# A change to a kernel

A Trainium2 kernel in raw Bass. Each change is traced through the code before it is run; then its result is given, and at the end why.

## The inputs

From the reference program:

~~~python
D_MODEL = 1024
BATCH = 1
SEQ = 256
DEPTH = 1
CHUNK = 64
D_CONV = D_MODEL
CONV_WIDTH = 31
SSM_EXPAND = 2
D_INNER = SSM_EXPAND * D_MODEL
HEAD_DIM = 64
N_SSM_HEADS = D_INNER // HEAD_DIM
D_STATE = 128
N_GROUPS = 4
SSM_CONV_WIDTH = 4
D_XBC = D_INNER + 2 * N_GROUPS * D_STATE
D_FF = ((8 * D_MODEL // 3 + 255) // 256) * 256
IN_COLS = 2 * D_CONV + D_INNER + D_XBC + N_SSM_HEADS + 2 * D_MODEL
NORM_EPS = 1e-6
LN_EPS = 1e-5
DEPTH_2 = 2
N_MIXERS = 2
A_HEADS = 8
A_DK = 128
A_DV = 128
A_CONV = 5
A_W = A_HEADS * A_DK
A_VW = A_HEADS * A_DV
A_CONV_CH = 2 * A_W + A_VW
A_IN = 2 * A_W + 2 * A_VW + 4 * A_HEADS
B_HEADS = 4
B_DK = 128
B_DV = 256
B_RANK = 16
B_TAU = 16.0
B_KW = B_HEADS * B_DK
B_VW = B_HEADS * B_DV
B_IN = 2 * B_KW + 2 * B_VW + 2 * B_RANK
D_FF_2 = 4 * D_MODEL
DEEPNORM_ALPHA = (2 * DEPTH_2) ** 0.25
DEEPNORM_BETA = (8 * DEPTH_2) ** -0.25
RMS_EPS = 1e-6
N_A_LAYERS = (DEPTH_2 + 1) // 2
N_B_LAYERS = DEPTH_2 // 2
F32 = jnp.float32
def setup_inputs(seed=0):
    out = dict(first_inputs(seed))
    for name, value in second_inputs(seed + 1).items():
        if name != "x":
            out[name + "_2"] = value
    return out
def setup_inputs(seed=0):
    import zlib
    import numpy as np
    out = dict(_drawn_inputs(seed))
    spreads = {}
    factors = {'b_ada_mix': 5.066,
     'conv_dw_b': 8.0,
     'conv_ln_w': 3.951,
     'conv_ln_b': 8.0,
     'ssm_conv_b': 8.0,
     'd_skip': 8.0,
     'ssm_norm_w': 2.867,
     'b_ada_ffn': 4.08,
     'a_norm_g_2': 8.0,
     'b_gate_b_2': 5.967,
     'b_norm_g_2': 8.0}
    for name, (base, spread) in spreads.items():
        noise = np.random.default_rng([zlib.crc32(name.encode()), seed]).standard_normal(out[name].shape)
        drawn = base * np.exp(spread * noise) if base else spread * noise
        out[name] = __import__('jax').numpy.asarray(drawn.astype(out[name].dtype))
    for name, factor in factors.items():
        out[name] = (out[name] * factor).astype(out[name].dtype)
    return out
~~~

## The kernel

This version passes the check below. Parts that the changes do not touch are left out, as marked.

~~~python
import math
from contextlib import ExitStack
import concourse.bass as bass
from concourse import mybir
F32 = mybir.dt.float32
F32R = mybir.dt.float32r
I32 = mybir.dt.int32
ALU = mybir.AluOpType
ACT = mybir.ActivationFunctionType
P = 128
T = 256
NT = T // P
D = 1024
DT = D // P
KT = 8
COLS = 256
D_INNER = 2048
NH = 32
NG = 4
D_FF = 2816
FF_T = D_FF // P
FF_CHUNKS = [6, 6, 5, 5]
D_FF2 = 4096
CW = 31
SW = 4
AW = 5
A_HEADS = 8
B_HEADS = 4
RMS_EPS = 1e-6
LN_EPS = 1e-5
ALPHA = (2 * 2) ** 0.25
def ds(a, n):
    return bass.ds(a, n)
class Chain:
    def __init__(self, eng, sem):
        self.eng, self.sem, self.n, self.off = eng, sem, 0, 0
    def link(self, ins):
        self.tick(ins)
        self.wait()
    def tick(self, ins):
        ins.then_inc(self.sem, 1)
        self.n += 1
    def wait(self, back=0):
        self.eng.wait_ge(self.sem, self.n - back + self.off)
    def loop(self, j, per, times):
        self.start, self.per, self.times = self.n, per, times
        self.off = j * per
    def done(self):
        assert self.n - self.start == self.per, (self.n - self.start, self.per)
        self.n, self.off = self.start + self.per * self.times, 0
class Section:
    def __init__(self, name, src, nb, kts=(KT,), lo="vector"):
        self.name, self.src, self.nb, self.kts = name, src, nb, list(kts)
        self.lo = lo
        self.step = 1
        self.chunks = len(self.kts)
def program(nc, a, out):
    def cols(w, c0, kt=KT):
        v = w.rearrange("(k p) c -> p k c", p=P)
        return lambda b: v[:, 0:kt, ds(b * COLS + c0, COLS)]
    def pairs(w, c0, c1):
        v = w.rearrange("(k p) c -> p k c", p=P)
        return lambda j, which: v[:, :, ds(j * COLS + (c1 if which else c0), COLS)]
# ... lines 64 to 66 left out
    OFF_Z, OFF_XBC = 2 * D, 2 * D + D_INNER
    OFF_DT = OFF_XBC + D_INNER + 2 * NG * P
    OFF_G = OFF_DT + NH
    A_QKV, A_Z = 3 * D, 3 * D
    A_BA = A_Z + D
    B_QK, B_V, B_R = D, D, 2 * D
    B_GL = 3 * D
    SECS = [
# ... lines 75 to 96 left out
    SEC = {s.name: s for s in SECS}
    ADA_FIRST = [("w_ada_mix", b) for b in range(8)]
    ADA_REST = [("w_ada_mix", b) for b in range(8, 12)] + [("w_ada_ffn", b) for b in range(12)]
    order = [("ada", n) for n in range(len(ADA_FIRST))]
    w = t = o = 0
    before = None
    for s in SECS:
        s.step = 2 if s.name in ("conv_out", "ssm_out", "w_out") else 1
        s.g0, s.w0, s.t0, s.o0 = len(order), w, t, o
        s.ahead = before is not None and before.lo == s.lo
# ... lines 107 to 109 left out
            order.append(("w", w + b))
            if s.step == 2:
                order.append(("ada", sum(k == "ada" for k, _ in order)))
        w, t, o = w + s.nb, t + 2 * s.nb, o + 2 * s.nb // s.chunks
        before = s
    before.next = None
    ADA_AT = [i for i, (k, _) in enumerate(order) if k == "ada"]
    assert len(ADA_AT) == len(ADA_FIRST) + len(ADA_REST)
    def kt_of(s, u):
        return s.kts[u % s.chunks]
    def over_blocks(eng, s, body, chain=None, per=0):
        turns = (s.nb - 1) // 4
        if turns:
            with eng.Fori(0, turns) as j:
                if chain:
                    chain.loop(j, per, turns)
                for u in range(4):
                    body(4 * j + u, u, False, j)
                if chain:
                    chain.done()
        for b in range(4 * turns, s.nb):
            body(b, b % 4, b == s.nb - 1, turns)
    with ExitStack() as ctx:
        TILE = T * 4
        base = (nc.sbuf_base + 63) // 64 * 64
        def at(name, tile, shape, dt=F32):
            return nc.alloc_sbuf_tensor_at(name, shape, dt, offset=base + int(tile * TILE))
        def psum(name, shape):
            return ctx.enter_context(nc.psum_tensor(name, shape, F32))
        def sem(name):
            return ctx.enter_context(nc.semaphore(name))
        raw = at("raw", 0, [P, 4, KT, COLS])
        whi = at("whi", 32, [P, 4, KT, P], F32R)
        wlo = at("wlo", 48, [P, 4, KT, P], F32R)
        X = at("X", 64, [P, DT, T])
        H = at("H", 72, [P, DT, T])
        HH = at("HH", 80, [P, DT, T], F32R)
        HL = at("HL", 88, [P, DT, T], F32R)
# ... lines 148 to 154 left out
        SM = 105
        small_at = [0]
        def small(name, n, dt=F32):
            ap = at(name, SM + small_at[0] / 256, [P, n], dt)
            small_at[0] += (n + 7) // 8 * 8
            assert small_at[0] <= 3 * 256
            return ap
# ... lines 162 to 168 left out
        AR = 108
        def ar(name, tile, shape, dt=F32):
            return at(name, AR + tile, shape, dt)
        UP = ar("UP", 0, [P, DT, T + CW - 1])
        UH = ar("UH", 0, [P, DT, T], F32R)
        ACC = ar("ACC", 9, [P, DT, T])
        UL = ar("UL", 9, [P, DT, T], F32R)
        XP = ar("XP", 17, [P, 4, T + SW - 1])
        XBC = ar("XBC", 22, [P, 24, T])
        Z = ar("Z", 46, [P, 16, T])
        YL = ar("YL", 46, [P, 16, T], F32R)
        G = ar("G", 62, [P, 16, T])
        CB = ar("CB", 78, [P, NG, 3 * P])
        LS = ar("LS", 84, [P, 2, 3 * P])
        ES = ar("ES", 87, [P, 2, 3 * P])
        XD = ar("XD", 90, [P, 2, NT, 64])
        XT = at("XT", 72, [P, 2, NT, 512])
        YSQ = at("YSQ", 80, [P, 16, T])
        YH = at("YH", 80, [P, 16, T], F32R)
        PRW = ar("PRW", 78, [P, 6, P])
        XIN = ar("XIN", 22, [P, NT, D])
        ADA = ar("ADA", 30, [P, 2 * D])
        MOD = ar("MOD", 95, [P, 48])
        NR = ar("NR", 96, [P, 2, T])
        HIDH = ar("HIDH", 0, [P, 32, T], F32R)
        HIDL = ar("HIDL", 32, [P, 32, T], F32R)
        TMP = ar("TMP", 64, [P, 4, T])
        TMQ = ar("TMQ", 68, [P, 4, T])
        acc = psum("acc", [P, 4, 512])
        pm = psum("pm", [P, 4, 512])
        landed = [sem(f"landed{i}") for i in range(4)]
        raw_used = sem("raw_used")
        ada_used = sem("ada_used")
        hi_ready = sem("hi_ready")
        w_used = sem("w_used")
        acc_free = sem("acc_free")
# ... lines 205 to 211 left out
        n_xc, n_mean, n_sq, n_sum, n_std, n_t, n_hh, n_hl = (sem(f"norm_{k}") for k in
                                                   ("xc", "mean", "sq", "sum", "std", "t", "hh", "hl"))
        ln_ok, full_ok, conv_ok, o_ok = sem("ln_ok"), sem("full_ok"), sem("conv_ok"), sem("o_ok")
        evac_a = sem("evac_a")
# ... lines 216 to 220 left out
        def param(name, ap, n):
            prow[name] = sum(r[1] for r in rows)
            rows.append((ap, n))
        def vec(v):
            return v.rearrange("(t p) -> t p", p=P)
# ... lines 226 to 244 left out
        NPAR = sum(n for _, n in rows)
        NPT = -(-NPAR // P)
        assert NPT <= 6
        def pc(name, i, n=1):
            return par[:, ds(i + prow[name], n)]
# ... lines 250 to 257 left out
        def bcast(v, n):
            return bass.AP(tensor=v.tensor, offset=v.offset, ap=[[0, P], [1, n]])
        def ada_src(name, b):
            w = a[name][0].rearrange("(k p) c -> p k c", p=P)
            if b < 8:
                return w[:, b, 0:2 * D]
            return w[:, 2 * (b - 8):2 * (b - 8) + 2, 2 * D:3 * D]
        @block.sync
        def _(sp):
            sp.dma_start(XIN[:], a["x"][0].rearrange("(t p) d -> p t d", p=P)).then_inc(x_in, 16)
            def slot_free(gb, w):
                if not isinstance(gb, int):
                    sp.wait_ge(raw_used, 2 * (w - 3))
                elif gb >= 4:
                    kind, n = order[gb - 4]
                    if kind == "w":
                        sp.wait_ge(raw_used, 2 * (n + 1))
                    else:
                        sp.wait_ge(ada_used, n + 1)
            def load_ada(n):
                name, b = (ADA_FIRST + ADA_REST)[n]
                gb = ADA_AT[n]
                slot_free(gb, None)
                dst = raw[:, gb % 4].rearrange("p k c -> p (k c)")
                if b >= 8:
                    dst = dst.rearrange("p (k c) -> p k c", k=2)
                sp.dma_start(dst, ada_src(name, b)).then_inc(landed[gb % 4], 16)
            for n in range(len(ADA_FIRST)):
                load_ada(n)
            def load(s, b, u, j):
                slot = (s.g0 + s.step * u) % 4
                slot_free(b * s.step + s.g0, b + s.w0)
                k = kt_of(s, u)
                if s.name == "ffn_in":
                    src = s.src(2 * j + u // 2, u % 2)
                elif s.chunks == 1:
                    src = s.src(b)
                else:
                    pair = 2 * j + u // 2 if s.chunks == 2 else j
                    k0 = sum(s.kts[:u % s.chunks])
                    src = s.src.rearrange("(k p) c -> p k c", p=P)[:, k0:k0 + k, ds(pair * COLS, COLS)]
                sp.dma_start(raw[:, slot, 0:k, :], src).then_inc(landed[slot], 16)
                if s.step == 2:
                    load_ada(order[s.g0 + 2 * b + 1][1])
            for n, s in enumerate(SECS):
                if s.name == "ffn_in":
                    sp.wait_ge(raw_used, 2 * s.w0)
                    sp.wait_ge(ada_used, len(ADA_AT))
                over_blocks(sp, s, lambda b, u, last, j, s=s: load(s, b, u, j))
            sp.wait_ge(out_sem, 16 * 2)
        def landed_wait(eng, s, b, u):
            gb = s.g0 + s.step * u
            eng.wait_ge(landed[gb % 4], 16 * (gb // 4 + 1) + 4 * s.step * (b - u))
        def split_hi(act, s, b, u, h):
            k = kt_of(s, u)
            if h == 0:
                landed_wait(act, s, b, u)
            tt = 2 * b + s.t0 + h
            act.wait_ge(w_used, tt + 1)
            act.activation(whi[:, (s.t0 + 2 * u + h) % 4, 0:k], raw[:, (s.g0 + s.step * u) % 4, 0:k, h * P:h * P + P],
                           ACT.Copy).then_inc(hi_ready, 1)
        def split_lo(v, s, b, u, h):
            k = kt_of(s, u)
            slot = (s.t0 + 2 * u + h) % 4
            if h == 0:
                landed_wait(v, s, b, u)
            v.wait_ge(w_used, 2 * b + s.t0 + h + 1)
            v.wait_ge(hi_ready, 2 * b + s.t0 + h + 1)
            v.tensor_tensor(wlo[:, slot, 0:k], raw[:, (s.g0 + s.step * u) % 4, 0:k, h * P:h * P + P],
                            whi[:, slot, 0:k].bitcast(F32), ALU.subtract).then_inc(raw_used, 1)
        def split_section(eng, split, s, evac, chain=None, per=0, extra=None):
            if split and not s.ahead:
                if split is split_lo:
                    eng.wait_ge(raw_used, 2 * s.w0)
                for h in range(2):
                    split(eng, s, 0, 0, h)
            def body(b, u, last, j):
                for h in range(2):
                    if split and not last:
                        split(eng, s, b + 1, u + 1, h)
                    elif split and s.next and s.next.ahead:
                        split(eng, s.next, 0, 0, h)
                if evac and (u + 1) % s.chunks == 0:
                    for h in range(2):
                        evac(b, u, h, j)
                if extra:
                    extra(b)
            over_blocks(eng, s, body, chain, per)
        def tile_done(eng, s, b, h):
            eng.wait_ge(w_used, 2 * b + s.t0 + h + 5)
        def out_slot(s, u, h):
            if s.chunks == 1:
                return (s.o0 + 2 * u + h) % 4
            if s.chunks == 2:
                return (s.o0 + u // 2 * 2 + h) % 4
            return (s.o0 + h) % 4
        def pe_section(pe, s, rhs, tok_major=False, free=None, ready=None):
            pe.wait_ge(acc_free, s.o0 + 4)
            over_blocks(pe, s, pe_block(pe, s, rhs, tok_major, free, ready))
        def pe_block(pe, s, rhs, tok_major=False, free=None, ready=None):
            def body(b, u, last, j, only=(0, 1)):
                k = kt_of(s, u)
                k0 = sum(s.kts[:u % s.chunks])
                first, final = u % s.chunks == 0, (u + 1) % s.chunks == 0
                for h in only:
                    tt = 2 * b + s.t0 + h
                    pe.wait_ge(hi_ready, tt + 1)
                    pe.wait_ge(raw_used, 2 * (b + s.w0) + h + 1)
                    if first:
                        if free:
                            free(b, u, h, j)
                        elif s.chunks == 1:
                            pe.wait_ge(acc_free, 2 * b + s.o0 + h + 1)
                        elif s.chunks == 2:
                            pe.wait_ge(acc_free, 4 * j + s.o0 + u // 2 * 2 + h + 1)
                        else:
                            pe.wait_ge(acc_free, 2 * j + s.o0 + h + 3)
                    slot, q = (s.t0 + 2 * u + h) % 4, out_slot(s, u, h)
                    if tok_major:
                        for tk in range(NT):
                            o_ = acc[:, q, tk * P:tk * P + P]
                            for i in range(k):
                                hh, hl = rhs(i)
                                pe.matmul(o_, hh[:, tk * P:tk * P + P], whi[:, slot, i], start=i == 0, stop=False)
                                pe.matmul(o_, hl[:, tk * P:tk * P + P], whi[:, slot, i], start=False, stop=False)
                                m = pe.matmul(o_, hh[:, tk * P:tk * P + P], wlo[:, slot, i], start=False, stop=i == k - 1)
                    else:
                        for i in range(k):
                            if ready and u == 0 and h == 0:
                                ready(i)
                            hh, hl = rhs(k0 + i)
                            pe.matmul(acc[:, q, 0:T], whi[:, slot, i], hh, start=first and i == 0, stop=False)
                            pe.matmul(acc[:, q, 0:T], whi[:, slot, i], hl, start=False, stop=False)
                            m = pe.matmul(acc[:, q, 0:T], wlo[:, slot, i], hh, start=False, stop=final and i == k - 1)
                    m.then_inc(w_used, 1)
            return body
        def hrhs(k):
            return HH[:, k], HL[:, k]
        def urhs(k):
            return UH[:, k], UL[:, k]
        def yrhs(k):
            return YH[:, k], YL[:, k]
        def hidrhs(k):
            return HIDH[:, k], HIDL[:, k]
        def each(ap, n):
            return bass.AP(tensor=ap.tensor, offset=ap.offset, ap=[ap.ap[0], [0, n], [1, T]])
        norm_list = [("mix", 0, X), ("conv", 1, ACC), ("ffn", 0, X), ("final", 0, X), ("ln1_0", 1, X), ("ln2_0", 1, X),
                     ("ln1_1", 1, X), ("ln2_1", 1, X)]
        NORM = {}
        for n, (name, mean, src) in enumerate(norm_list):
            NORM[name] = (n, mean, sum(m for _, m, _ in norm_list[:n]), src)
        HN = {"mix": 0, "ffn": 1, "final": 2, "gdn": 3, "ln1_0": 4, "ln2_0": 5, "gla": 6, "ln1_1": 7, "ln2_1": 8}
        FULL = {"mix": 0, "final": 1, "ln1_0": 2, "ln2_0": 3, "ln1_1": 4}
        BEFORE = {"ffn": "w_out", "final": "ffn_down", "ln1_0": "a_out", "ln2_0": "mlp2_0", "ln1_1": "b_out",
                  "ln2_1": "mlp2_1"}
        def src_ready(eng, name, k):
            if name == "mix":
                eng.wait_ge(x_ok, k // 2 + 1)
            elif name == "conv":
                eng.wait_ge(conv_ok, 1)
            else:
                eng.wait_ge(acc_free, SEC[BEFORE[name]].o0 + 4 + k + 1)
        def norm_pe(pe, name):
            n, mean, nm, src = NORM[name]
            if mean:
                for k in range(DT):
                    src_ready(pe, name, k)
                    m = pe.matmul(pm[:, 0, 0:T], ones, src[:, k], start=k == 0, stop=k == DT - 1)
                m.then_inc(n_mean, 1)
            sq = SQ[name]
            for k in range(DT):
                pe.wait_ge(n_sq, 8 * n + k + 1)
                m = pe.matmul(pm[:, 1, 0:T], ones, sq[:, k], start=k == 0, stop=k == DT - 1)
            m.then_inc(n_sum, 1)
        def norm_act(act, name, shift, dst=None):
            n, mean, nm, src = NORM[name]
            sq = SQ[name]
            for k in range(DT):
                if mean:
                    act.wait_ge(n_xc, 8 * nm + k + 1)
                else:
                    src_ready(act, name, k)
                act.activation(sq[:, k], src[:, k], ACT.Square).then_inc(n_sq, 1)
            act.wait_ge(n_sum, n + 1)
            inv_sqrt(act, NR[:, 1], pm[:, 1, 0:T], D, 1 if mean else 0, n_std)
            for k in range(DT):
                act.wait_ge(n_t, 8 * n + k + 1)
                if name == "conv":
                    act.activation(H[:, k], sq[:, k], ACT.Silu, bias=shift(k)).then_inc(u_s, 1)
                    act.wait_ge(u_s, k + 1)
                    act.activation(UH[:, k], H[:, k], ACT.Copy).then_inc(u_hi, 1)
                else:
                    d_ = (HH if dst is None else dst)[:, k]
                    if shift is None:
                        act.activation(d_, sq[:, k], ACT.Copy).then_inc(n_hh, 1)
                    else:
                        act.activation(d_, sq[:, k], ACT.Identity, bias=shift(k)).then_inc(n_hh, 1)
        def inv_sqrt(act, dst, x, size, eps, done):
            act.activation(dst, x, ACT.Ln, bias=sc[:, eps:eps + 1], scale=1.0 / size).then_inc(ln_ok, 1)
            ln_count[0] += 1
            act.wait_ge(ln_ok, ln_count[0])
            act.activation(dst, dst, ACT.Exp, scale=-0.5).then_inc(done, 1)
        ln_count = [0]
        def norm_dve(v, name, scale, shift):
            n, mean, nm, src = NORM[name]
            sq = SQ[name]
            if mean:
                v.wait_ge(n_mean, nm + 1)
                for k in range(DT):
                    v.scalar_tensor_tensor(src[:, k], pm[:, 0, 0:T], -1.0 / D, src[:, k], ALU.mult, ALU.add)\
                     .then_inc(n_xc, 1)
            v.wait_ge(n_std, n + 1)
            for k in range(DT):
                v.scalar_tensor_tensor(sq[:, k], src[:, k], scale(k), NR[:, 1], ALU.mult, ALU.mult).then_inc(n_t, 1)
            if name == "ln2_1":
                return
            for k in range(DT):
                if name == "conv":
                    v.wait_ge(u_hi, k + 1)
                    v.tensor_tensor(UL[:, k], H[:, k], UH[:, k].bitcast(F32), ALU.subtract).then_inc(u_lo, 1)
                    continue
                v.wait_ge(n_hh, 8 * HN[name] + k + 1)
                if shift is None:
                    v.tensor_tensor(HL[:, k], sq[:, k], HH[:, k].bitcast(F32), ALU.subtract).then_inc(n_hl, 1)
                else:
                    v.scalar_tensor_tensor(HL[:, k], sq[:, k], shift(k), HH[:, k].bitcast(F32), ALU.add, ALU.subtract)\
                     .then_inc(n_hl, 1)
        def norm_pool(pool, name, shift, dst):
            n = NORM[name][0]
            for k in range(DT):
                pool.wait_ge(n_t, 8 * n + k + 1)
                pool.tensor_scalar(dst[:, k], SQ[name][:, k], shift(k) if shift else 0.0, None, ALU.add)\
                    .then_inc(full_ok, 1)
        def mod_col(i):
            return lambda k: MOD[:, i + k:i + k + 1]
        def par_col(name, i=0):
            return lambda k: pc(name, i + k)
        SQX = ar("SQX", 72, [P, DT, T])
        SQ = {name: SQX for name in NORM}
# ... lines 497 to 499 left out
        QKV = ar("QKV", 0, [P, 24, T])
        ZA = ar("ZA", 24, [P, 8, T])
        VT = ar("VT", 32, [P, NT, D])
        lm = ar("lm", 84, [P, 7, 2, P])
        gm = ar("gm", 80, [P, 7, P])
        KS = ar("KS", 40, [P, 2, T])
        LF = ar("LF", 42, [P, 2, 3 * P])
        LB = ar("LB", 45, [P, 2, 3 * P])
        DF = ar("DF", 48, [P, 2, 3 * P])
        DB = ar("DB", 51, [P, 2, 3 * P])
        ATT = ar("ATT", 54, [P, 2, 4 * P])
        KDX = ar("KDX", 58, [P, 2, 2 * P])
        AM = ar("AM", 60, [P, 2, 2, 4 * P])
        XI = ar("XI", 68, [P, 2, 4 * P])
        ZI = ar("ZI", 72, [P, 2, 4 * P])
        PS = ar("PS", 76, [P, 2, 4 * P])
        VN = ar("VN", 20, [P, 2, 4 * P])
        RH = ar("RH", 16, [P, 2, 2 * P])
        QK2 = ar("QK2", 0, [P, 8, T])
        VT2 = ar("VT2", 8, [P, NT, D])
        RG = ar("RG", 16, [P, 8, T])
        LA = ar("LA", 24, [P, 8, T])
        LT = ar("LT", 32, [P, 8, T])
        BS = ar("BS", 40, [P, 8, T])
# ... lines 524 to 526 left out
        BH = ar("BH", 54, [P, 2, T])
        QKH = ar("QKH", 56, [P, 2, T])
        VH = ar("VH", 58, [P, NT, T])
        DD = ar("DD", 60, [P, 2, 2, T])
        KQ = ar("KQ", 64, [P, 2, 2, T])
        SS = ar("SS", 68, [P, NT, T])
        XOUT = ar("XOUT", 0, [P, NT, D])
# ... lines 534 to 540 left out
        u_s, u_hi, u_lo = sem("u_s"), sem("u_hi"), sem("u_lo")
# ... lines 542 to 566 left out
        EV = {"xbc": 0, "ffn_in": 24, "a_qkv": 46, "mlp1_0": 70, "mlp1_1": 102}
        def bank(u, i):
            return (pm if u else acc)[:, i]
        def ffn_in_pe(pe):
            s = SEC["ffn_in"]
            def free(b, u, h, j):
                m = 2 * j + u // 2
                if u % 2 == 0:
                    pe.wait_ge(evac_a, 2 * m + EV["ffn_in"] + h - 1)
                else:
                    pe.wait_ge(acc_free, 4 * m + s.o0 + 2 * h + 2)
            pe_section(pe, s, hrhs, free=free, ready=lambda k: pe.wait_ge(n_hl, 8 * HN["ffn"] + k + 1))
        @block.gpsimd
        def _(pool):
            c = Chain(pool, gchain)
            c.link(pool.memset(ident[:], 0.0))
            c.link(pool.affine_select(out=ident[:], in_=ident[:], compare_op=ALU.not_equal, fill=1.0, base=0,
                                      pattern=[[-1, P]], channel_multiplier=1))
            pool.nop().then_inc(masks, 1)
            def tri(ap, cm, step, base_):
                c.link(pool.affine_select(out=ap, in_=ap, compare_op=ALU.is_ge, fill=0.0, base=base_,
                                          pattern=[[step, P]], channel_multiplier=cm))
# ... lines 589 to 597 left out
            def lo_section(s):
                split_section(pool, split_lo, s, None)
# ... lines 600 to 652 left out
                    def half(ap, side):
                        return ap.rearrange("p (n t b) -> p n t b", n=nb, t=2)[:, :, side]
                    def edge(ap, side, i):
                        e = half(ap, side)[:, :, i:i + 1]
                        return bass.AP(tensor=e.tensor, offset=e.offset, ap=[e.ap[0], [2 * b, nb], [0, b]])
# ... lines 658 to 666 left out
        def _(act):
# ... lines 668 to 684 left out
            def o_hi(i):
                act.wait_ge(o_ok, i + 1)
                act.activation(HH[:], H[:], ACT.Copy).then_inc(n_hh, 8)
            def conv_b(b, u, h, j):
                tile_done(act, SEC["conv_b"], b, h)
                act.activation(G[:, ds(2 * b + h, 1)], acc[:, out_slot(SEC["conv_b"], u, h), 0:T], ACT.Sigmoid)\
                   .then_inc(acc_free, 1)
# ... lines 692 to 697 left out
            act.activation(gab[:, 16:32], gab[:, 16:32], ACT.Exp).then_inc(ez, 1)
            def conv_first(s, dst, w, bias):
                def evac(b, u, h, j):
                    tile_done(act, s, b, h)
                    act.activation(dst[:, ds(2 * b + h, 1)], acc[:, out_slot(s, u, h), 0:T], ACT.Identity,
                                   scale=pc(w[0], 2 * b + h + w[1]), bias=pc(bias, 2 * b + h) if bias else 0.0)\
                       .then_inc(evac_a, 1)
                return evac
            split_section(act, split_hi, SEC["xbc"], conv_first(SEC["xbc"], XBC, ("ssm_conv_w", 3 * 24), "ssm_conv_b"))
            def table_evac(s, dst, func):
                def evac(b, u, h, j):
                    tile_done(act, s, b, h)
                    act.activation(dst[:, ds(2 * b + h, 1)], acc[:, out_slot(s, u, h), 0:T], func)\
                       .then_inc(acc_free, 1)
                return evac
            split_section(act, split_hi, SEC["z"], table_evac(SEC["z"], Z, ACT.Silu))
            act.wait_ge(acc_free, SEC["xbc"].o0 + 24 + 4)
            act.activation(XBC[:], XBC[:], ACT.Silu).then_inc(xbc_ok, 1)
            act.sem_inc(e_ok, 2)
# ... lines 717 to 721 left out
                    for u in range(2):
                        act.wait_ge(seg_p, 16 * j + 2 * q + u + 3)
                        act.wait_ge(y_p, 16 * j + 2 * q + u + 1)
                        act.activation(ES[:, u], pm[:, u, 0:3 * P], ACT.Exp).then_inc(e_ok, 1)
                    gates(b, ub, hb, j)
            norm_act(act, "conv", par_col("conv_ln_b"))
            act.wait_ge(ysum, 1)
            inv_sqrt(act, NR4[:], pm[:, 0:2].rearrange("p b (g t) -> p (b g) t", g=2), D_INNER // NG, 0, ystd)
            for k in range(16):
                if k % 4 == 0:
                    act.wait_ge(yn, k // 4 + 1)
                act.activation(YH[:, k], XBC[:, k], ACT.Copy, scale=pc("ssm_norm_w", k)).then_inc(yhi, 1)
            split_section(act, split_hi, SEC["conv_out"], None)
            split_section(act, split_hi, SEC["ssm_out"], None)
            act.wait_ge(mg_ok, 1)
            act.activation(UH[:], H[:], ACT.Copy).then_inc(mg_hi, 1)
            split_section(act, split_hi, SEC["w_out"], None)
            act.wait_ge(mod_ok, 1)
            norm_act(act, "ffn", mod_col(24))
            def ffn_gate(b, u, h, j):
                if u % 2 == 0:
                    tile_done(act, SEC["ffn_in"], b, h)
                    q = (u // 2) * 2 + h
                    act.wait_ge(acc_free, 2 * b + SEC["ffn_in"].o0 + 2 * h - 2)
                    act.activation(TMP[:, q], acc[:, out_slot(SEC["ffn_in"], u, h), 0:T], ACT.Silu)\
                       .then_inc(evac_a, 1)
            split_section(act, split_hi, SEC["ffn_in"], ffn_gate)
            split_section(act, split_hi, SEC["ffn_down"], None)
            norm_act(act, "final", None)
            split_section(act, split_hi, SEC["a_qkv"], conv_first(SEC["a_qkv"], QKV, ("a_conv", 2 * 24), None))
            split_section(act, split_hi, SEC["a_z"], table_evac(SEC["a_z"], ZA, ACT.Silu))
            act.wait_ge(acc_free, SEC["a_qkv"].o0 + 24 + 4)
            act.activation(QKV[:], QKV[:], ACT.Silu).then_inc(qkv_ok, 1)
            act.wait_ge(ba_p, 1)
            act.activation(bet[:], pm[:, 2, 0:2 * NH].rearrange("p (t c) -> p t c", t=NT)[:, :, 0:16], ACT.Sigmoid)\
               .then_inc(bet_ok, 1)
            act.wait_ge(sp_x, 2)
            act.activation(spt[2][:, 0:32], spt[1][:, 0:32], ACT.Exp, scale=-1.0).then_inc(sp_e, 1)
            def l2_act(i, size):
                act.wait_ge(l2_sum, i + 1)
                inv_sqrt(act, SQX[:], acc[:].rearrange("p b (h t) -> p (b h) t", h=2), size, 0, l2_std)
            l2_act(0, 1)
            l2_act(1, 1)
            for q in range(4):
                act.wait_ge(vt_p, q + 1)
                act.activation(VT[:, q // 2, ds((q % 2) * 512, 512)], pm[:, q], ACT.Copy).then_inc(vt_ok, 1)
# ... lines 768 to 783 left out
            def mlp(k):
                s = SEC[f"mlp1_{k}"]
                def relu(b, u, h, j):
                    q = (2 * u + h) % 4
                    tile_done(act, s, b, h)
                    act.wait_ge(hid_lo, 2 * b + 32 * k + h + 1)
                    act.activation(TMP[:, q], acc[:, out_slot(s, u, h), 0:T], ACT.Relu).then_inc(acc_free, 1)
                    act.wait_ge(acc_free, 2 * b + s.o0 + h + 5)
                    act.activation(HIDH[:, ds(2 * b + h, 1)], TMP[:, q], ACT.Square).then_inc(evac_a, 1)
                split_section(act, split_hi, s, relu)
                split_section(act, split_hi, SEC[f"mlp2_{k}"], None)
                norm_act(act, f"ln2_{k}", par_col("ln2_b", 8 * k), X if k else None)
# ... lines 796 to 799 left out
            def b_qk(b, u, h, j):
                tile_done(act, SEC["b_qk"], b, h)
                act.activation(QK2[:, ds(2 * b + h, 1)], acc[:, out_slot(SEC["b_qk"], u, h), 0:T], ACT.Copy,
                               scale=P ** -0.5 if b < 2 else 1.0).then_inc(acc_free, 1)
            def b_v(b, u, h, j):
                tile_done(act, SEC["b_v"], b, h)
                act.activation(VT2[:, :, ds((2 * b + h) * P, P)],
                               acc[:, out_slot(SEC["b_v"], u, h), 0:T].rearrange("p (t c) -> p t c", t=NT), ACT.Copy)\
                   .then_inc(acc_free, 1)
# ... lines 809 to 842 left out
        def _(v):
# ... lines 844 to 852 left out
            def ada_step(dst, src, k, first, free):
                if first:
                    ins = v.tensor_scalar(dst, src, cs[:, k:k + 1], None, ALU.mult)
                else:
                    ins = v.scalar_tensor_tensor(dst, src, cs[:, k:k + 1], dst, ALU.mult, ALU.add)
                if free:
                    ins.then_inc(ada_used, 1)
                else:
                    c.link(ins)
# ... lines 862 to 873 left out
            def o_lo(i, name):
                v.nop().then_inc(o_ok, 1)
                v.wait_ge(n_hh, 8 * HN[name] + 8)
                v.tensor_tensor(HL[:], H[:], HH[:].bitcast(F32), ALU.subtract).then_inc(n_hl, 8)
            c.link(v.memset(UP[:], 0.0))
            split_section(v, split_lo, SEC["conv_b"], None)
            def conv_a(b, u, h, j):
                tile_done(v, SEC["conv_a"], b, h)
                v.tensor_tensor(UP[:, ds(2 * b + h, 1), CW - 1:], acc[:, out_slot(SEC["conv_a"], u, h), 0:T],
                                G[:, ds(2 * b + h, 1)], ALU.mult).then_inc(acc_free, 1)
# ... lines 884 to 929 left out
            def tap(pair, w_, u):
                i = 2 * pair + u
                src = UP[:, ds(i, 1), w_:w_ + T]
                d_ = ACC[:, ds(i, 1)]
                wt = pc("conv_dw_w", i + w_ * DT)
                if w_ == 0:
                    c.tick(v.tensor_scalar(d_, src, wt, pc("conv_dw_b", i), ALU.mult, ALU.add))
                else:
                    c.wait(1)
                    c.tick(v.scalar_tensor_tensor(d_, src, wt, d_, ALU.mult, ALU.add))
# ... lines 940 to 948 left out
            def xs_copy(g_, slot, tk):
                v.wait_ge(xs_t, 2 * g_ + tk + 1)
                v.tensor_copy(XT[:, slot, tk], pm[:, 3]).then_inc(xs_ok, 1)
# ... lines 952 to 1020 left out
            def conv_out(b, u, h, j):
                tile_done(v, SEC["conv_out"], b, h)
                i = 2 * b + h
                v.tensor_tensor(H[:, ds(i, 1)], acc[:, out_slot(SEC["conv_out"], u, h), 0:T], G[:, ds(i, 1)], ALU.mult)\
                 .then_inc(acc_free, 1)
            split_section(v, None, SEC["conv_out"], conv_out, extra=ada_rest)
            def ssm_out(b, u, h, j):
                s = SEC["ssm_out"]
                tile_done(v, s, b, h)
                i = 4 * j + 2 * (u // 2) + h
                gt = G[:, ds(i + 8, 1)]
                v.tensor_tensor(gt, acc[:, out_slot(s, u, h), 0:T], gt, ALU.mult).then_inc(acc_free, 1)
                v.wait_ge(acc_free, 4 * j + s.o0 + 2 * (u // 2) + h + 5)
                c.tick(v.tensor_tensor(H[:, ds(i, 1)], H[:, ds(i, 1)], gt, ALU.add))
            v.wait_ge(acc_free, SEC["ssm_out"].o0 + 4)
            split_section(v, None, SEC["ssm_out"], ssm_out, c, 4, extra=lambda b: ada_rest(4 + b))
            c.wait()
# ... lines 1038 to 1046 left out
            v.nop().then_inc(mod_ok, 1)
            def residual(s, scale):
                def evac(b, u, h, j):
                    tile_done(v, s, b, h)
                    i = 2 * b + h if s.chunks == 1 else 2 * j + h
                    xt_, ot = X[:, ds(i, 1)], acc[:, out_slot(s, u, h), 0:T]
                    if scale is None:
                        v.scalar_tensor_tensor(xt_, xt_, ALPHA, ot, ALU.mult, ALU.add).then_inc(acc_free, 1)
                    else:
                        v.scalar_tensor_tensor(xt_, ot, MOD[:, ds(i + scale, 1)], xt_, ALU.mult, ALU.add)\
                         .then_inc(acc_free, 1)
                return evac
            split_section(v, None, SEC["w_out"], residual(SEC["w_out"], 16), extra=lambda b: ada_rest(12 + b))
            v.wait_ge(ada_used, 8 + 16)
            v.nop().then_inc(rest_part, 1)
            v.wait_ge(rest_sum, 2)
            c.link(v.tensor_tensor(MOD[:, 40:48], pm[:, 3, 24:32], pc("b_ada_ffn", 16, 8), ALU.add))
            norm_dve(v, "ffn", mod_col(32), mod_col(24))
            def ffn_up(b, u, h, j):
                s = SEC["ffn_in"]
                if u % 2 == 1:
                    tile_done(v, s, b, h)
                    q = (u // 2) * 2 + h
                    pair2 = 4 * j + 2 * (u // 2) + h
                    v.wait_ge(evac_a, EV["ffn_in"] + 4 * j + 2 * (u // 2) + h + 1)
                    v.tensor_tensor(TMQ[:, q], acc[:, out_slot(s, u, h), 0:T], TMP[:, q], ALU.mult)\
                     .then_inc(acc_free, 2)
                    v.wait_ge(acc_free, 8 * j + s.o0 + 4 * (u // 2) + 2 * h + 6)
                    c.link(v.tensor_copy(HIDH[:, ds(pair2, 1)], TMQ[:, q]))
                    c.tick(v.tensor_tensor(HIDL[:, ds(pair2, 1)], TMQ[:, q],
                                           HIDH[:, ds(pair2, 1)].bitcast(F32), ALU.subtract))
                    c.wait()
# ... lines 1079 to 1106 left out
            with v.Fori(0, A_HEADS // 2) as j:
                NK = 2 * (2 + 3) + 2 * 6
                c.loop(j, NK, A_HEADS // 2)
                def gcol(t_, d, tk, u):
                    return t_[:, tk, ds(2 * j + u + 8 * d, 1)]
# ... lines 1112 to 1172 left out
            def head_norm(i):
                v.tensor_tensor(SQX[:], H[:], H[:], ALU.mult).then_inc(l2_sq, 1)
                v.wait_ge(l2_std, i + 1)
                c.link(v.tensor_tensor(H[:], H[:], SQX[:], ALU.mult))
# ... lines 1177 to 1188 left out
                def lo(b, u, h, j):
                    q = (2 * u + h) % 4
                    i = 2 * b + h
                    v.wait_ge(evac_a, EV[s.name] + 2 * b + h + 1)
                    c.link(v.tensor_tensor(TMQ[:, q], TMP[:, q], TMP[:, q], ALU.mult))
                    v.tensor_tensor(HIDL[:, ds(i, 1)], TMQ[:, q], HIDH[:, ds(i, 1)].bitcast(F32), ALU.subtract)\
                     .then_inc(hid_lo, 1)
# ... lines 1196 to 1233 left out
                def scores(lv):
                    return pm[:, lv % 4, 0:T].rearrange("p (t c) -> p t c", t=2)
                def take(lv):
                    m = gm[:, lv]
                    mask = bass.AP(tensor=m.tensor, offset=m.offset, ap=[m.ap[0], [0, 2], [1, P]])
                    v.copy_predicated(diag, mask.bitcast(I32), scores(lv)).then_inc(s_ok, 1)
# ... lines 1240 to 1267 left out
        def _(pe):
# ... lines 1269 to 1281 left out
                    m = pe.transpose(pm[:, bk, (i % 4) * P:(i % 4) * P + n], PRW[0:n, i, :], ident[0:n, 0:n])
                m.then_inc(par_t, 1)
            def ada_sums(n, src, done, i0=0):
                for i in range(i0, n):
                    m = pe.matmul(pm[:, 3, i:i + 1], src[:, i * P:i * P + P], ones[:, 0:1], start=True, stop=True)
                m.then_inc(done, 1)
            pe.wait_ge(ada_part, 1)
            ada_sums(16, ADA, ada_sum)
            norm_pe(pe, "mix")
            def h_parts(name):
                return lambda k: pe.wait_ge(n_hl, 8 * HN[name] + k + 1)
            pe_section(pe, SEC["conv_b"], hrhs, ready=h_parts("mix"))
            pe_section(pe, SEC["conv_a"], hrhs)
            def small_tok(w_, src, done):
                pe.wait_ge(dt_in, 16 * 8)
                for tk in range(NT):
                    for k in range(DT):
                        m = pe.matmul(pm[:, 2, tk * NH:tk * NH + NH], src[:, k, tk * P:tk * P + P], w_[:, k],
                                      start=k == 0, stop=k == DT - 1)
                m.then_inc(done, 1)
            pe.wait_ge(full_ok, 8 * FULL["mix"] + 8)
            small_tok(ws1, H, dt_p)
            pe_section(pe, SEC["xbc"], hrhs)
            pe_section(pe, SEC["z"], hrhs)
            pe.wait_ge(xbc_ok, 1)
            def xs_turn(g_, tk):
                pe.wait_ge(xs_ok, 2 * g_ + tk + 1)
                for i in range(4):
                    m = pe.transpose(pm[:, 3, i * P:i * P + P], XBC[:, 4 * g_ + i, tk * P:tk * P + P], ident[:])
                m.then_inc(xs_t, 1)
            pe.sem_inc(xs_ok, 1)
            pe.wait_ge(acc_free, SEC["g"].o0 + 4)
            for gi in range(NG):
                b_, c_ = XBC[:, 16 + gi], XBC[:, 20 + gi]
# ... lines 1316 to 1348 left out
            pe.wait_ge(n_std, NORM["conv"][0] + 1)
            for gi in range(NG):
                for k in range(4):
                    m = pe.matmul(pm[:, gi // 2, (gi % 2) * T:(gi % 2) * T + T], ones, YSQ[:, 4 * gi + k],
                                  start=k == 0, stop=k == 3)
            m.then_inc(ysum, 1)
            pe_section(pe, SEC["conv_out"], urhs, ready=lambda k: pe.wait_ge(u_lo, k + 1))
            pe.wait_ge(ylo, 16)
            pe_section(pe, SEC["ssm_out"], yrhs)
            pe.wait_ge(rest_part, 1)
            ada_sums(24, ADA2, rest_sum)
            pe.wait_ge(mg_lo, 1)
            pe_section(pe, SEC["w_out"], urhs)
# ... lines 1362 to 1372 left out
            def l2_pe(i, tiles):
                pe.wait_ge(l2_sq, i + 1)
                for k in range(8):
                    o_ = acc[:, k // 2, (k % 2) * T:(k % 2) * T + T]
                    for m_ in range(tiles):
                        m = pe.matmul(o_, ones, SQX[:, k // tiles * tiles + m_], start=m_ == 0, stop=m_ == tiles - 1)
                m.then_inc(l2_sum, 1)
            pe.wait_ge(acc_free, SEC["a_out"].o0 + 4)
            l2_pe(0, 1)
            pe.wait_ge(l2_std, 1)
# ... lines 1383 to 1460 left out
            def mlp(k):
                pe_section(pe, SEC[f"mlp1_{k}"], hrhs, ready=h_parts(f"ln1_{k}"))
                pe.wait_ge(hid_lo, 32 * k + 32 + 4)
                pe_section(pe, SEC[f"mlp2_{k}"], hidrhs)
                norm_pe(pe, f"ln2_{k}")
# ... lines 1466 to 1516 left out
_INS = ["x", "c", "w_ada_mix", "b_ada_mix", "norm_mix_w", "w_in", "conv_dw_w", "conv_dw_b", "conv_ln_w",
# ... lines 1518 to 1521 left out
def kernel(**inputs):
# ... lines 1523 to 1527 left out
    for name in _INS:
        x = _np.ascontiguousarray(inputs[name])
        arrays[f"in_{name}"] = x
        args[name] = nc.dram_tensor(f"in_{name}", x.shape, mybir.dt.from_np(x.dtype), kind="ExternalInput").ap()
    out = nc.dram_tensor("out_x", (1, T, D), F32, kind="ExternalOutput").ap()
# ... lines 1533 to 1535 left out
~~~

## The check

Each version is built for the chip and then run in the instruction-level simulator with its race detector on. The run must end, and the outputs must be finite and agree with the reference within bounds. A version can fail by a data race, a semaphore race, a deadlock, NaN or inf, wrong values, a read of memory that it has not written, or a refusal by the build. The simulator fills memory that was never written with NaN and refuses most reads of bytes that still belong to an earlier tile.

## Change 1, to the kernel above

~~~diff
--- before.py
+++ after.py
@@ -113,6 +113,9 @@
         w, t, o = w + s.nb, t + 2 * s.nb, o + 2 * s.nb // s.chunks
         before = s
     before.next = None
+    for s in SECS:
+        s.hi_ahead = s.name not in ("conv_b", "ffn_in")
+        s.lo_done = s.ahead or s.name == "ffn_in"
     ADA_AT = [i for i, (k, _) in enumerate(order) if k == "ada"]
     assert len(ADA_AT) == len(ADA_FIRST) + len(ADA_REST)
     def kt_of(s, u):
@@ -326,7 +329,9 @@
             v.tensor_tensor(wlo[:, slot, 0:k], raw[:, (s.g0 + s.step * u) % 4, 0:k, h * P:h * P + P],
                             whi[:, slot, 0:k].bitcast(F32), ALU.subtract).then_inc(raw_used, 1)
         def split_section(eng, split, s, evac, chain=None, per=0, extra=None):
-            if split and not s.ahead:
+            ahead = s.hi_ahead if split is split_hi else s.lo_done
+            next_ahead = s.next and (s.next.hi_ahead if split is split_hi else s.next.ahead)
+            if split and not ahead:
                 if split is split_lo:
                     eng.wait_ge(raw_used, 2 * s.w0)
                 for h in range(2):
@@ -335,7 +340,7 @@
                 for h in range(2):
                     if split and not last:
                         split(eng, s, b + 1, u + 1, h)
-                    elif split and s.next and s.next.ahead:
+                    elif split and next_ahead:
                         split(eng, s.next, 0, 0, h)
                 if evac and (u + 1) % s.chunks == 0:
                     for h in range(2):
@@ -351,12 +356,38 @@
             if s.chunks == 2:
                 return (s.o0 + u // 2 * 2 + h) % 4
             return (s.o0 + h) % 4
+        def pe_first(pe, s, rhs, ready, b, u, j):
+            hi_part, lo_part = ready
+            for h in range(2):
+                pe.wait_ge(hi_ready, 2 * b + s.t0 + h + 1)
+                pe.wait_ge(raw_used, 2 * (b + s.w0) + h + 1)
+                if s.name == "ffn_in":
+                    pe.wait_ge(evac_a, 2 * (2 * j + u // 2) + EV["ffn_in"] + h - 1)
+                else:
+                    pe.wait_ge(acc_free, 2 * b + s.o0 + h + 1)
+                slot, q = (s.t0 + 2 * u + h) % 4, out_slot(s, u, h)
+                for i in range(KT):
+                    if h == 0:
+                        hi_part(i)
+                    hh, hl = rhs(i)
+                    pe.matmul(acc[:, q, 0:T], whi[:, slot, i], hh, start=i == 0, stop=False)
+                    pe.matmul(acc[:, q, 0:T], wlo[:, slot, i], hh, start=False, stop=False)
+            for h in range(2):
+                slot, q = (s.t0 + 2 * u + h) % 4, out_slot(s, u, h)
+                for i in range(KT):
+                    if h == 0:
+                        lo_part(i)
+                    m = pe.matmul(acc[:, q, 0:T], whi[:, slot, i], rhs(i)[1], start=False, stop=i == KT - 1)
+                m.then_inc(w_used, 1)
         def pe_section(pe, s, rhs, tok_major=False, free=None, ready=None):
             pe.wait_ge(acc_free, s.o0 + 4)
             over_blocks(pe, s, pe_block(pe, s, rhs, tok_major, free, ready))
         def pe_block(pe, s, rhs, tok_major=False, free=None, ready=None):
             def body(b, u, last, j, only=(0, 1)):
                 k = kt_of(s, u)
+                if ready and u == 0:
+                    pe_first(pe, s, rhs, ready, b, u, j)
+                    return
                 k0 = sum(s.kts[:u % s.chunks])
                 first, final = u % s.chunks == 0, (u + 1) % s.chunks == 0
                 for h in only:
@@ -383,8 +414,6 @@
                                 m = pe.matmul(o_, hh[:, tk * P:tk * P + P], wlo[:, slot, i], start=False, stop=i == k - 1)
                     else:
                         for i in range(k):
-                            if ready and u == 0 and h == 0:
-                                ready(i)
                             hh, hl = rhs(k0 + i)
                             pe.matmul(acc[:, q, 0:T], whi[:, slot, i], hh, start=first and i == 0, stop=False)
                             pe.matmul(acc[:, q, 0:T], whi[:, slot, i], hl, start=False, stop=False)
@@ -432,6 +461,7 @@
         def norm_act(act, name, shift, dst=None):
             n, mean, nm, src = NORM[name]
             sq = SQ[name]
+            act.preload_act_table_set("natural_log_exp_and_others")
             for k in range(DT):
                 if mean:
                     act.wait_ge(n_xc, 8 * nm + k + 1)
@@ -575,7 +605,8 @@
                     pe.wait_ge(evac_a, 2 * m + EV["ffn_in"] + h - 1)
                 else:
                     pe.wait_ge(acc_free, 4 * m + s.o0 + 2 * h + 2)
-            pe_section(pe, s, hrhs, free=free, ready=lambda k: pe.wait_ge(n_hl, 8 * HN["ffn"] + k + 1))
+            pe_section(pe, s, hrhs, free=free, ready=(lambda k: pe.wait_ge(n_hh, 8 * HN["ffn"] + k + 1),
+                                                                lambda k: pe.wait_ge(n_hl, 8 * HN["ffn"] + k + 1)))
         @block.gpsimd
         def _(pool):
             c = Chain(pool, gchain)
@@ -725,6 +756,7 @@
                         act.activation(ES[:, u], pm[:, u, 0:3 * P], ACT.Exp).then_inc(e_ok, 1)
                     gates(b, ub, hb, j)
             norm_act(act, "conv", par_col("conv_ln_b"))
+            act.preload_act_table_set("natural_log_exp_and_others")
             act.wait_ge(ysum, 1)
             inv_sqrt(act, NR4[:], pm[:, 0:2].rearrange("p b (g t) -> p (b g) t", g=2), D_INNER // NG, 0, ystd)
             for k in range(16):
@@ -758,6 +790,7 @@
             act.wait_ge(sp_x, 2)
             act.activation(spt[2][:, 0:32], spt[1][:, 0:32], ACT.Exp, scale=-1.0).then_inc(sp_e, 1)
             def l2_act(i, size):
+                act.preload_act_table_set("natural_log_exp_and_others")
                 act.wait_ge(l2_sum, i + 1)
                 inv_sqrt(act, SQX[:], acc[:].rearrange("p b (h t) -> p (b h) t", h=2), size, 0, l2_std)
             l2_act(0, 1)
@@ -1061,6 +1094,9 @@
             v.nop().then_inc(rest_part, 1)
             v.wait_ge(rest_sum, 2)
             c.link(v.tensor_tensor(MOD[:, 40:48], pm[:, 3, 24:32], pc("b_ada_ffn", 16, 8), ALU.add))
+            v.wait_ge(raw_used, 2 * SEC["ffn_in"].w0)
+            for h in range(2):
+                split_lo(v, SEC["ffn_in"], 0, 0, h)
             norm_dve(v, "ffn", mod_col(32), mod_col(24))
             def ffn_up(b, u, h, j):
                 s = SEC["ffn_in"]
@@ -1285,11 +1321,12 @@
                 for i in range(i0, n):
                     m = pe.matmul(pm[:, 3, i:i + 1], src[:, i * P:i * P + P], ones[:, 0:1], start=True, stop=True)
                 m.then_inc(done, 1)
+            norm_pe(pe, "mix")
             pe.wait_ge(ada_part, 1)
             ada_sums(16, ADA, ada_sum)
-            norm_pe(pe, "mix")
             def h_parts(name):
-                return lambda k: pe.wait_ge(n_hl, 8 * HN[name] + k + 1)
+                return (lambda k: pe.wait_ge(n_hh, 8 * HN[name] + k + 1),
+                        lambda k: pe.wait_ge(n_hl, 8 * HN[name] + k + 1))
             pe_section(pe, SEC["conv_b"], hrhs, ready=h_parts("mix"))
             pe_section(pe, SEC["conv_a"], hrhs)
             def small_tok(w_, src, done):
@@ -1352,7 +1389,8 @@
                     m = pe.matmul(pm[:, gi // 2, (gi % 2) * T:(gi % 2) * T + T], ones, YSQ[:, 4 * gi + k],
                                   start=k == 0, stop=k == 3)
             m.then_inc(ysum, 1)
-            pe_section(pe, SEC["conv_out"], urhs, ready=lambda k: pe.wait_ge(u_lo, k + 1))
+            pe_section(pe, SEC["conv_out"], urhs, ready=(lambda k: pe.wait_ge(u_hi, k + 1),
+                                                                        lambda k: pe.wait_ge(u_lo, k + 1)))
             pe.wait_ge(ylo, 16)
             pe_section(pe, SEC["ssm_out"], yrhs)
             pe.wait_ge(rest_part, 1)
~~~

### Trace

1. The diff, in order.
 - Section flags: `hi_ahead` is true for all but conv_b and ffn_in, and `lo_done = s.ahead or s.name == "ffn_in"`.
 - `split_section`: the opening split now uses these flags, and the hand-over at the last block uses `hi_ahead` for split_hi and still `ahead` for split_lo (whi, wlo, raw, `hi_ready`, `raw_used`).
 - `pe_first`: for u == 0 with `ready`, whi·hh and wlo·hh for both halves, then whi·hl (acc banks, `w_used`). `pe_block` branches to it and drops its old `ready(i)`.
 - Table preloads in `norm_act`, before the `ysum` wait, and in `l2_act`.
 - `ready` becomes a pair for ffn_in, `h_parts` and conv_out (`n_hh`/`n_hl`, `u_hi`/`u_lo`).
 - DVE: a wait on `raw_used` and two `split_lo` calls for ffn_in before `norm_dve(v, "ffn")`.
 - PE: `norm_pe(pe, "mix")` moves above the `ada_part` wait.

2. Flags on ScalarE. `hi_ready` is incremented once per tile, in tile order, and split_hi waits `w_used >= tt+1`. The `+5` in `tile_done` shows that `w_used` carries a head start of 4, so tile tt needs tile tt-4 consumed. For a hand-over at b = nb-1, the new section's tiles t0 and t0+1 need tiles t0-4 and t0-3, which are block nb-2 of the old section. ScalarE has already evacuated or passed that block, so it does not block itself there. whi slot (t0+h)%4 was last read by those same matmuls. This closes by the `w_used` wait.

3. Can a raw slot be reloaded under the early high part? SP waits for `raw_used` of the slot's former block, and split_lo raises it only after `hi_ready` of the same tile. A new low-part engine also waits `raw_used >= 2*s.w0` before its first split, so increments from the two engines stay ordered. The section g on ScalarE runs in a loop around `gates` that is partly left out; whether it splits conv_out's first block is not printed, and nothing is inferred from it.

4. `pe_first` banks. At u = 0, h = 0 and h = 1, `out_slot` gives banks o0%4 and (o0+1)%4, which differ. Each bank gets start at i = 0 of its first pass and stop at i = 7 of the low pass. The Trainium skill's PSUM page states that the first matmul clears the written bits of one 2 KiB bank only, so the second open group does not disturb the first. Each tile sums the same 24 products. Its two `w_used` increments come in tile order after both groups.

5. Does delaying `w_used` for h = 0 starve the splits? pe_first needs `hi_ready` and `raw_used` for tiles tt and tt+1. Those splits need `w_used` for tiles tt-4 and tt-3, from an earlier block. No increment of the current block is needed. For ffn_in the evac_a wait equals the one in `free` for even u: at j = 0, u = 0 it is 24+h-1. At j = 1 it is 4+24+h-1, supplied by the previous turn.

6. Readiness pairs. HH[:,k] is written by the activation that increments `n_hh`, and HL[:,k] by the DVE operation that increments `n_hl`. The high pass waits `n_hh >= 8*HN+k+1` for each k and the low pass waits `n_hl` likewise. At h = 1 all eight have been met in h = 0. For conv_out, UH is guarded by `u_hi` and UL by `u_lo`. Every operand read has its writer's wait.

7. Preloads. They choose the set holding Ln and Exp. The skill's ScalarE page says that this set has both, and that the back end places loads before activations that need others. They change no data or semaphore in the printed code.

8. `norm_pe("mix")` moved. It reads the squares after `n_sq` and writes bank pm[:,1]; `ada_sums` writes pm[:,3]. The squares depend on `x_ok`, not on MOD, in `norm_act`. The printed norm lines contain no cycle through `ada_sum`: its consumer is needed for scale and shift, later than `n_sq`. The preliminary lines on the other engines are partly unseen.

9. DVE's new ffn_in low split. Before `norm_dve`, DVE issues `v.wait_ge(raw_used, 2 * SEC["ffn_in"].w0)`, then in split_lo the landed wait, `w_used >= t0+1` and `v.wait_ge(hi_ready, 2 * b + s.t0 + h + 1)`, which is t0+1 for b = h = 0. Can the landed wait pass? SP needs all 20 `ada_used` (8 + 12 from the lists, plus 4 rest: 8+16 = 24) and `raw_used` at 2*w0. DVE has already passed `v.wait_ge(ada_used, 8 + 16)`, so the load can go out.

10. Who supplies `hi_ready` t0+1? Only split_hi on ScalarE. PE waits for tt+1 before reading tile tt, so this semaphore carries no head start. ScalarE order: w_out's split_section, `act.wait_ge(mod_ok, 1)`, `norm_act(act, "ffn", mod_col(24))`, then `split_section(act, split_hi, SEC["ffn_in"], ffn_gate)`. In w_out's last block, `next_ahead` is `ffn_in.hi_ahead`, which is False because ffn_in is in the excluded tuple. No tile of ffn_in is split there. After w_out, `hi_ready` is exactly t0.

11. Can ScalarE pass norm_act first? `mod_ok` comes earlier on DVE. The squares follow w_out's residuals, PE supplies `n_sum`, and inv_sqrt raises `n_std`. Then k = 0 meets `act.wait_ge(n_t, 8 * n + k + 1)`. With n = 2 for ffn the value is 17. Norms mix and conv supply 16 in total. The 17th comes from `norm_dve(v, "ffn", ...)`, which stands after the new split_lo calls in DVE's own stream.

12. The cycle: DVE waits for `hi_ready` = t0+1; ScalarE would raise it only after norm_act; norm_act waits for `n_t` = 17; DVE would raise that only after split_lo. PE meanwhile waits for `hi_ready` in pe_first and can release neither. Pool issues no hi split. In the old code DVE ran norm_dve first, and the low split inside split_section came afterwards, so the cycle is new.

13. Correction to step 9: ADA_REST has 4 + 12 = 16 entries and ADA_FIRST has 8, total 24; the count of 20 was wrong. The load still goes out, so the stop is at `hi_ready`, not at the landing.

14. Weighing. The reordered PSUM groups, readiness pairs and early high splits close on printed waits. The left-out lines of section g's loop are no ground for a fault. The DVE/ScalarE cycle around ffn_in depends on no timing and is met on every schedule, in the first layer. The forecast is a stop in which the engines wait on each other.

Verdict before the run: it deadlocks (chance of passing: 4 in 100).

### Result

The version deadlocked.

~~~text
DeadlockException: Deadlock detected!
simulate(): machine quiescent with 14 timeline(s) still parked — deadlock:
  Core 0: DVE waits for ACT, ACT waits for DVE.
  The program has branches, so an instruction said to be still to come may never run.
  Core 0: DVE is stuck at I-7930 (TensorTensor, kernel.py:329): hi_ready (Sem106) is 104 and must be >= 105. ACT I-2616 (Activation, kernel.py:320) would add 1, but comes 9 instructions after I-2599, where ACT is stuck; 155 more instructions would add to
~~~

## Trying a fix

Steps 10 to 12 found it: `hi_ready` is 104, ffn_in's `s.t0`; DVE's line 329 needs 105, whose split by ACT (I-2616) follows its stop at I-2599. The message is cut. The `hi_ahead` exclusion must spare ffn_in, so ACT splits before `norm_act`, matching DVE's order.

~~~diff
--- before.py
+++ after.py
@@ -115,5 +115,5 @@
     before.next = None
     for s in SECS:
-        s.hi_ahead = s.name not in ("conv_b", "ffn_in")
+        s.hi_ahead = s.name != "conv_b"
         s.lo_done = s.ahead or s.name == "ffn_in"
     ADA_AT = [i for i, (k, _) in enumerate(order) if k == "ada"]
~~~

ScalarE now raises `hi_ready` to 106 in w_out's last block, and the opening split of ffn_in is skipped, so the count stays right. That block newly waits for ffn_in's load, hence for `raw_used` and 24 `ada_used`; the printed suppliers need nothing later from ScalarE. Risks are left-out lines of `ada_rest` and a fault in later sections that the stop hid; neither weighs heavily. Chance of passing: 87 in 100.

The patched version passed the check.

The run confirms that splitting ffn_in's first high tiles in w_out's last block ends the stop; the version was not run on a chip. The patch cures the fault, but ScalarE now holds the ffn squares back until ffn_in's load has landed. "must spare ffn_in" is too strong: the two `split_lo` calls could instead follow the eight `n_t` increments inside `norm_dve` (by the printed waits; not run). The change's other hunks passed together, so none is proven alone.

## Why change 1 failed

The rule comes from the code: each engine's stream meets its waits in order, so a wait cannot be met by work queued behind it. Before the change both engines finished the ffn norm before ffn_in's opening splits, which kept the order consistent. The Trainium skill's page on debugging hangs lists an unsatisfiable set of semaphore waits as a cause, so a chip would hang too (not run).

The trace in hindsight. The forecast was right, by the true cause. Steps 10 to 12 decided it: no early high split for ffn_in, and both releases behind the blocked instructions.

Step 9 is false in "all 20 `ada_used` (8 + 12 from the lists, plus 4 rest": ADA_FIRST has 8 entries and ADA_REST 4 + 12 = 16, so the count is 24. Step 13 corrected this. Step 4 is wrong in "come in tile order after both groups": the increment for h = 0 rides on that tile's own last matmul, before the low pass of h = 1. This does not touch the verdict.

Step 3 left section g's loop open and step 8 the preliminary lines; neither was needed. The failing run says nothing of accuracy or later layers. The patched version passed the whole check, so the rest of the change showed no second fault there.

To carry over. When a semaphore-waiting step is moved ahead of other work on one engine, find the engine that raises that semaphore and check that its earlier waits need nothing from the work now behind the moved step.
